# ScalarE start-up sequence of the first mixer block: the Sqrt warm-up activation and its source operand

A Trainium2 kernel in raw Bass, reviewed for correctness before it was run.

## The reference

~~~python
import math
import jax
import jax.numpy as jnp
from jax import lax
import numpy as np
D_MODEL = 1024
BATCH = 1
SEQ = 256
DEPTH = 2
N_A_LAYERS = DEPTH // 2
N_B_LAYERS = DEPTH - N_A_LAYERS
NORM_EPS = 1e-6
MEM_LEN = 256
MEM_HEADS = 4
MEM_HEAD_DIM = D_MODEL // 8
MEM_WIDTH = MEM_HEADS * MEM_HEAD_DIM
SSD_HEAD_DIM = 64
SSD_INNER = 3 * D_MODEL // 2
SSD_HEADS = SSD_INNER // SSD_HEAD_DIM
SSD_GROUPS = 4
SSD_STATE = 128
CONV_WIDTH = 4
SSD_CHUNK = 128
DT_MIN = 1e-3
DT_MAX = 1e-1
CONV_CH = SSD_INNER + 2 * SSD_GROUPS * SSD_STATE
A_IN_WIDTH = SSD_INNER + CONV_CH + SSD_HEADS + MEM_WIDTH
A_MIX_WIDTH = SSD_INNER + MEM_WIDTH
HEAD_DIM = 64
Q_HEADS = D_MODEL // HEAD_DIM
KV_HEADS = 4
WINDOW = 128
ATTN_BLOCK = 128
ROT_DIM = HEAD_DIM // 4
ROPE_THETA = 500000.0
Q_WIDTH = Q_HEADS * HEAD_DIM
KV_WIDTH = KV_HEADS * HEAD_DIM
B_MIX_WIDTH = Q_WIDTH + MEM_WIDTH
N_EXPERT_GROUPS = 4
EXPERTS_PER_GROUP = 8
N_EXPERTS = N_EXPERT_GROUPS * EXPERTS_PER_GROUP
TOP_K_IN_GROUP = 2
D_EXPERT = D_MODEL // 2
kernel_name = 'yoco_ssd_swa_sink_memory_hmoe'
def rms_norm(x, w):
    xf = x.astype(jnp.float32)
    y = xf * lax.rsqrt(jnp.mean(xf * xf, axis=-1, keepdims=True) + NORM_EPS)
    return (y * w.astype(jnp.float32)).astype(x.dtype)
def partial_rope(x, positions):
    half = ROT_DIM // 2
    inv_freq = ROPE_THETA ** (-2.0 * jnp.arange(half, dtype=jnp.float32) / ROT_DIM)
    ang = positions.astype(jnp.float32)[:, None] * inv_freq[None, :]
    cos = jnp.cos(ang)[None, :, None, :]
    sin = jnp.sin(ang)[None, :, None, :]
    xf = x.astype(jnp.float32)
    x1, x2, rest = xf[..., :half], xf[..., half:ROT_DIM], xf[..., ROT_DIM:]
    out = jnp.concatenate([x1 * cos - x2 * sin, x2 * cos + x1 * sin, rest], axis=-1)
    return out.astype(x.dtype)
def memory_cross_attention(q, mem, norm_w, w_kv):
    bsz, s, _ = q.shape
    m = mem.shape[1]
    kv = (rms_norm(mem, norm_w) @ w_kv).reshape(bsz, m, 2, MEM_HEADS, MEM_HEAD_DIM)
    k, v = kv[:, :, 0], kv[:, :, 1]
    qh = q.reshape(bsz, s, MEM_HEADS, MEM_HEAD_DIM)
    scores = jnp.einsum('bshd,bmhd->bhsm', qh, k, preferred_element_type=jnp.float32) * (MEM_HEAD_DIM ** -0.5)
    p = jax.nn.softmax(scores, axis=-1).astype(v.dtype)
    return jnp.einsum('bhsm,bmhd->bshd', p, v).reshape(bsz, s, MEM_WIDTH)
def causal_depthwise_conv(x, w, b):
    out = lax.conv_general_dilated(
        x, w[:, None, :].astype(x.dtype), window_strides=(1,),
        padding=((CONV_WIDTH - 1, 0),), dimension_numbers=('NWC', 'WIO', 'NWC'),
        feature_group_count=x.shape[-1])
    return out + b.astype(x.dtype)
def ssd_chunked_scan(x, dt, a, bmat, cmat):
    bsz, s = x.shape[0], x.shape[1]
    nc = s // SSD_CHUNK
    r = SSD_HEADS // SSD_GROUPS
    def to_chunks(t):
        return jnp.moveaxis(t.reshape(bsz, nc, SSD_CHUNK, *t.shape[2:]), 1, 0)
    xdt = (x * dt[..., None]).reshape(bsz, s, SSD_GROUPS, r, SSD_HEAD_DIM)
    adt = (dt * a).reshape(bsz, s, SSD_GROUPS, r)
    causal = jnp.tril(jnp.ones((SSD_CHUNK, SSD_CHUNK), dtype=bool))[None, :, :, None, None]
    def step(state, inp):
        xc, ac, bc, cc = inp
        acum = jnp.cumsum(ac, axis=1)
        seg = acum[:, :, None] - acum[:, None, :]
        decay = jnp.exp(jnp.where(causal, seg, -jnp.inf))
        cb = jnp.einsum('blgn,bsgn->blsg', cc, bc)
        y_diag = jnp.einsum('blsgr,bsgrp->blgrp', cb[..., None] * decay, xc)
        y_off = jnp.einsum('blgn,bgrpn->blgrp', cc, state) * jnp.exp(acum)[..., None]
        a_last = acum[:, -1]
        to_end = jnp.exp(a_last[:, None] - acum)
        new_state = state * jnp.exp(a_last)[..., None, None] + jnp.einsum(
            'bsgn,bsgrp->bgrpn', bc, xc * to_end[..., None])
        return new_state, y_diag + y_off
    state0 = jnp.zeros((bsz, SSD_GROUPS, r, SSD_HEAD_DIM, SSD_STATE), jnp.float32)
    _, y = lax.scan(step, state0, (to_chunks(xdt), to_chunks(adt), to_chunks(bmat), to_chunks(cmat)))
    return jnp.moveaxis(y, 0, 1).reshape(bsz, s, SSD_HEADS, SSD_HEAD_DIM)
def ssd_memory_mixer(h, mem, norm_w, in_w, conv_w, conv_b, dt_bias, a_log, d_skip, gnorm_w, out_w, mem_norm_w, mem_w_kv):
    bsz, s, _ = h.shape
    f32 = jnp.float32
    proj = rms_norm(h, norm_w) @ in_w
    z, xbc, dt, q_mem = jnp.split(proj, [SSD_INNER, SSD_INNER + CONV_CH, SSD_INNER + CONV_CH + SSD_HEADS], axis=-1)
    xbc = jax.nn.silu(causal_depthwise_conv(xbc, conv_w, conv_b))
    xs, bm, cm = jnp.split(xbc, [SSD_INNER, SSD_INNER + SSD_GROUPS * SSD_STATE], axis=-1)
    xs = xs.astype(f32).reshape(bsz, s, SSD_HEADS, SSD_HEAD_DIM)
    dt = jax.nn.softplus(dt.astype(f32) + dt_bias.astype(f32))
    a = -jnp.exp(a_log.astype(f32))
    y = ssd_chunked_scan(xs, dt, a,
                         bm.astype(f32).reshape(bsz, s, SSD_GROUPS, SSD_STATE),
                         cm.astype(f32).reshape(bsz, s, SSD_GROUPS, SSD_STATE))
    y = y + d_skip.astype(f32)[:, None] * xs
    y = y.reshape(bsz, s, SSD_INNER) * jax.nn.silu(z.astype(f32))
    yg = y.reshape(bsz, s, SSD_GROUPS, SSD_INNER // SSD_GROUPS)
    yg = yg * lax.rsqrt(jnp.mean(yg * yg, axis=-1, keepdims=True) + NORM_EPS)
    y = (yg.reshape(bsz, s, SSD_INNER) * gnorm_w.astype(f32)).astype(h.dtype)
    m = memory_cross_attention(q_mem, mem, mem_norm_w, mem_w_kv)
    return jnp.concatenate([y, m], axis=-1) @ out_w
def shared_kv(h, norm_w, w_kv, positions):
    bsz, s, _ = h.shape
    kv = (rms_norm(h, norm_w) @ w_kv).reshape(bsz, s, 2, KV_HEADS, HEAD_DIM)
    return partial_rope(kv[:, :, 0], positions), kv[:, :, 1]
def sliding_window_sink_attention(q, k, v, sinks):
    bsz, s = q.shape[0], q.shape[1]
    nblk = s // ATTN_BLOCK
    g = Q_HEADS // KV_HEADS
    f32 = jnp.float32
    qb = jnp.moveaxis(q.reshape(bsz, nblk, ATTN_BLOCK, KV_HEADS, g, HEAD_DIM), 1, 0)
    pad = ((0, 0), (ATTN_BLOCK, 0), (0, 0), (0, 0))
    kp, vp = jnp.pad(k, pad), jnp.pad(v, pad)
    t_idx = jnp.arange(ATTN_BLOCK)[:, None]
    s_idx = jnp.arange(2 * ATTN_BLOCK)[None, :]
    band = (s_idx > t_idx + ATTN_BLOCK - WINDOW) & (s_idx <= t_idx + ATTN_BLOCK)
    sink = sinks.astype(f32).reshape(KV_HEADS, g)[None, :, :, None]
    scale = HEAD_DIM ** -0.5
    def one_block(args):
        i, qi = args
        start = i * ATTN_BLOCK
        ki = lax.dynamic_slice_in_dim(kp, start, 2 * ATTN_BLOCK, axis=1)
        vi = lax.dynamic_slice_in_dim(vp, start, 2 * ATTN_BLOCK, axis=1)
        valid = band & (start - ATTN_BLOCK + s_idx >= 0)
        sc = jnp.einsum('bqhgd,bkhd->bhgqk', qi, ki, preferred_element_type=f32) * scale
        sc = jnp.where(valid, sc, -jnp.inf)
        mx = jnp.maximum(jnp.max(sc, axis=-1), sink)
        p = jnp.exp(sc - mx[..., None])
        denom = jnp.sum(p, axis=-1) + jnp.exp(sink - mx)
        return jnp.einsum('bhgqk,bkhd->bqhgd', (p / denom[..., None]).astype(vi.dtype), vi)
    out = lax.map(one_block, (jnp.arange(nblk), qb))
    return jnp.moveaxis(out, 0, 1).reshape(bsz, s, Q_WIDTH)
def swa_memory_mixer(h, k_sh, v_sh, mem, positions, norm_w, in_w, sinks, out_w, mem_norm_w, mem_w_kv):
    bsz, s, _ = h.shape
    proj = rms_norm(h, norm_w) @ in_w
    q, q_mem = jnp.split(proj, [Q_WIDTH], axis=-1)
    q = partial_rope(q.reshape(bsz, s, Q_HEADS, HEAD_DIM), positions)
    att = sliding_window_sink_attention(q, k_sh, v_sh, sinks)
    m = memory_cross_attention(q_mem, mem, mem_norm_w, mem_w_kv)
    return jnp.concatenate([att, m], axis=-1) @ out_w
def hierarchical_moe(h, norm_w, rg_w, rg_b, re_w, re_b, w_gate, w_up, w_down):
    bsz, s, d = h.shape
    f32 = jnp.float32
    xt = rms_norm(h, norm_w).reshape(-1, d)
    group_p = jax.nn.softmax((xt @ rg_w).astype(f32) + rg_b.astype(f32), axis=-1)
    g_w, g_idx = lax.top_k(group_p, 1)
    exp_logits = ((xt @ re_w).astype(f32) + re_b.astype(f32)).reshape(-1, N_EXPERT_GROUPS, EXPERTS_PER_GROUP)
    in_group = jnp.einsum('tg,tge->te', jax.nn.one_hot(g_idx[:, 0], N_EXPERT_GROUPS, dtype=f32), exp_logits)
    e_val, e_idx = lax.top_k(in_group, TOP_K_IN_GROUP)
    e_w = jax.nn.softmax(e_val, axis=-1) * g_w
    expert_id = g_idx * EXPERTS_PER_GROUP + e_idx
    gates = jnp.sum(jax.nn.one_hot(expert_id, N_EXPERTS, dtype=f32) * e_w[..., None], axis=1).astype(xt.dtype)
    out = jnp.zeros_like(xt)
    for e in range(N_EXPERTS):
        he = jax.nn.silu(xt @ w_gate[e]) * (xt @ w_up[e])
        out = out + gates[:, e:e + 1] * (he @ w_down[e])
    return out.reshape(bsz, s, d)
def setup_inputs(seed: int = 0) -> dict:
    key = jax.random.key(seed)
    ks = iter(jax.random.split(key, 40))
    f32 = jnp.float32
    d, na, nb = D_MODEL, N_A_LAYERS, N_B_LAYERS
    def nrm(shape, scale):
        return jax.random.normal(next(ks), shape, f32) * scale
    def gain(shape):
        return 1.0 + nrm(shape, 0.02)
    x = nrm((BATCH, SEQ, d), 1.0)
    mem = nrm((BATCH, MEM_LEN, d), 1.0)
    a_norm_w = gain((na, d))
    a_in_w = nrm((na, d, A_IN_WIDTH), d ** -0.5)
    a_conv_w = nrm((na, CONV_WIDTH, CONV_CH), CONV_WIDTH ** -0.5)
    a_conv_b = nrm((na, CONV_CH), 0.01)
    dt0 = jnp.exp(jax.random.uniform(next(ks), (na, SSD_HEADS), f32, math.log(DT_MIN), math.log(DT_MAX)))
    a_dt_bias = dt0 + jnp.log(-jnp.expm1(-dt0))
    a_a_log = jnp.log(jax.random.uniform(next(ks), (na, SSD_HEADS), f32, 1.0, 16.0))
    a_d_skip = gain((na, SSD_HEADS))
    a_gnorm_w = gain((na, SSD_INNER))
    a_out_w = nrm((na, A_MIX_WIDTH, d), A_MIX_WIDTH ** -0.5)
    kv_norm_w = gain((d,))
    w_kv = nrm((d, 2 * KV_WIDTH), d ** -0.5)
    b_norm_w = gain((nb, d))
    b_in_w = nrm((nb, d, B_MIX_WIDTH), d ** -0.5)
    b_sinks = nrm((nb, Q_HEADS), 0.5)
    b_out_w = nrm((nb, B_MIX_WIDTH, d), B_MIX_WIDTH ** -0.5)
    mem_norm_w = gain((DEPTH, d))
    mem_w_kv = nrm((DEPTH, d, 2 * MEM_WIDTH), d ** -0.5)
    ffn_norm_w = gain((DEPTH, d))
    router_group_w = nrm((DEPTH, d, N_EXPERT_GROUPS), d ** -0.5)
    router_group_b = nrm((DEPTH, N_EXPERT_GROUPS), 0.01)
    router_expert_w = nrm((DEPTH, d, N_EXPERTS), d ** -0.5)
    router_expert_b = nrm((DEPTH, N_EXPERTS), 0.01)
    w_gate = nrm((DEPTH, N_EXPERTS, d, D_EXPERT), d ** -0.5)
    w_up = nrm((DEPTH, N_EXPERTS, d, D_EXPERT), d ** -0.5)
    w_down = nrm((DEPTH, N_EXPERTS, D_EXPERT, d), D_EXPERT ** -0.5)
    final_norm_w = gain((d,))
    return {'x': x, 'mem': mem, 'a_norm_w': a_norm_w, 'a_in_w': a_in_w, 'a_conv_w': a_conv_w,
            'a_conv_b': a_conv_b, 'a_dt_bias': a_dt_bias, 'a_a_log': a_a_log, 'a_d_skip': a_d_skip,
            'a_gnorm_w': a_gnorm_w, 'a_out_w': a_out_w, 'kv_norm_w': kv_norm_w, 'w_kv': w_kv,
            'b_norm_w': b_norm_w, 'b_in_w': b_in_w, 'b_sinks': b_sinks, 'b_out_w': b_out_w,
            'mem_norm_w': mem_norm_w, 'mem_w_kv': mem_w_kv, 'ffn_norm_w': ffn_norm_w,
            'router_group_w': router_group_w, 'router_group_b': router_group_b,
            'router_expert_w': router_expert_w, 'router_expert_b': router_expert_b,
            'w_gate': w_gate, 'w_up': w_up, 'w_down': w_down, 'final_norm_w': final_norm_w}
def reference(x, mem, a_norm_w, a_in_w, a_conv_w, a_conv_b, a_dt_bias, a_a_log, a_d_skip,
              a_gnorm_w, a_out_w, kv_norm_w, w_kv, b_norm_w, b_in_w, b_sinks, b_out_w,
              mem_norm_w, mem_w_kv, ffn_norm_w, router_group_w, router_group_b,
              router_expert_w, router_expert_b, w_gate, w_up, w_down, final_norm_w):
    positions = jnp.arange(x.shape[1], dtype=jnp.int32)
    h = x
    k_sh = v_sh = None
    for layer in range(DEPTH):
        if layer < N_A_LAYERS:
            i = layer
            h = h + ssd_memory_mixer(h, mem, a_norm_w[i], a_in_w[i], a_conv_w[i], a_conv_b[i],
                                     a_dt_bias[i], a_a_log[i], a_d_skip[i], a_gnorm_w[i], a_out_w[i],
                                     mem_norm_w[layer], mem_w_kv[layer])
        else:
            j = layer - N_A_LAYERS
            if j == 0:
                k_sh, v_sh = shared_kv(h, kv_norm_w, w_kv, positions)
            h = h + swa_memory_mixer(h, k_sh, v_sh, mem, positions, b_norm_w[j], b_in_w[j],
                                     b_sinks[j], b_out_w[j], mem_norm_w[layer], mem_w_kv[layer])
        h = h + hierarchical_moe(h, ffn_norm_w[layer], router_group_w[layer], router_group_b[layer],
                                 router_expert_w[layer], router_expert_b[layer],
                                 w_gate[layer], w_up[layer], w_down[layer])
    return rms_norm(h, final_norm_w)
_drawn_inputs = setup_inputs
def setup_inputs(seed=0):
    import zlib
    import numpy as np
    out = dict(_drawn_inputs(seed))
    spreads = {}
    factors = {'kv_norm_w': 4.029,
     'b_norm_w': 8.0,
     'b_sinks': 38.834,
     'mem_norm_w': 4.036,
     'router_group_b': 4.23,
     'router_expert_b': 2.948,
     'final_norm_w': 9.728}
    for name, (base, spread) in spreads.items():
        noise = np.random.default_rng([zlib.crc32(name.encode()), seed]).standard_normal(out[name].shape)
        drawn = base * np.exp(spread * noise) if base else spread * noise
        out[name] = jnp.asarray(drawn.astype(out[name].dtype))
    for name, factor in factors.items():
        out[name] = (out[name] * factor).astype(out[name].dtype)
    return out
~~~

## The kernel before

This version read memory that it had not written, or went out of bounds:

~~~text
RuntimeError: Attempt to read data for sbuf tensor norm_ss (id: 9) accessed memory that's uninitialized
~~~

Parts that the change does not touch are left out, as marked.

~~~python
from contextlib import ExitStack
import numpy as np
import concourse.bass as bass
from concourse import mybir
F32 = mybir.dt.float32
I32 = mybir.dt.int32
ALU = mybir.AluOpType
ACT = mybir.ActivationFunctionType
X = mybir.AxisListType.X
P = 128
D = 1024
KD = D // P
SEQ = 256
NT = SEQ // P
EPS = 1e-6
SSD_HEADS, SSD_GROUPS, HP = 24, 4, 64
HG = SSD_HEADS // SSD_GROUPS
INNER = SSD_HEADS * HP
GW = INNER // SSD_GROUPS
CONV_CH = INNER + 2 * SSD_GROUPS * P
NCONV = CONV_CH // P
MEM_HEADS = 4
MEM_SCALE = float(P) ** -0.5
Q_HEADS, KV_HEADS, HD, HALF_ROT = 16, 4, 64, 8
ATT_SCALE = float(HD) ** -0.5
NG, EG = 4, 8
NE = NG * EG
DE = D // 2
NEG = -1e30
DT_ROWS = 32
GRAN = 2048
OWN, LATE = 11, 6
SLOTS = OWN + LATE
TOKS = 64
NBANK = 8
QUADS, IN_QUAD = 8, 4
WIDE = 4
OVER_ROUNDS = 4
FIRST_FIELDS = [("a_norm", KD), ("ones", P), ("conv_w", NCONV * 4), ("conv_b", NCONV), ("dt_w", KD * DT_ROWS), ("dt_sum", SSD_HEADS),
                ("dt_bias", SSD_HEADS), ("a_log", SSD_HEADS)]
FIELDS = FIRST_FIELDS + [
# ... lines 42 to 45 left out
FIRST_SMALL = sum(w for _, w in FIRST_FIELDS)
AT = {}
# ... lines 48 to 51 left out
SMALL = _n
TILES_A, TILES_B = 15, 7
# ... lines 54 to 57 left out
UNITS_OF = units_of()
NU = len(UNITS_OF)
SIDE = [NU - 4, NU - 2]
# ... lines 61 to 97 left out
LATE_A = [OWN + i for i in (4, 5, 0, 1, 2, 3)]
LATE_B = [OWN + i for i in (4, 0, 1, 2, 3, 5)]
JOB_AT = place_jobs()
JOB_OF = {at: job for job, at in JOB_AT.items()}
FIRST_JOBS = SLOTS
FIRST_TILES = 2
KEPT = [JOB_AT["mixer", B0 + n, half][0] for n in range(FIRST_TILES) for half in range(2)]
OVER_SLOTS = [slot for slot in range(SLOTS) if slot not in KEPT]
# ... lines 106 to 115 left out
class Core:
    def __init__(self, nc, ins, out, ctx):
# ... lines 118 to 120 left out
        self.xs = self.sb("xs", NT * D)
        self.norm_ss = self.sb("norm_ss", 8)
        self.norm_r = self.sb("norm_r", 8)
        self.pos = self.sb("pos", NT * NE)
        self.over = self.sb("over", NT * NE)
        self.gates = self.sb("gates", NT * NE)
        self.counts = self.sb("counts", NE)
        self.most = ctx.enter_context(nc.sbuf_tensor("most", [P, 1], I32))
        self.quad_at = ctx.enter_context(nc.sbuf_tensor("quad_at", [P, QUADS], I32))
        self.banks = [ctx.enter_context(nc.psum_tensor(f"bank{i}", [P, 512], F32)) for i in range(NBANK)]
# ... lines 131 to 138 left out
    def sb(self, name, n, ctx=None):
        return (ctx or self.ctx).enter_context(self.nc.sbuf_tensor(name, [P, n], F32))
# ... lines 141 to 143 left out
    def sem(self, name):
        return self.ctx.enter_context(self.nc.semaphore(name))
# ... lines 146 to 283 left out
class Norm:
    def __init__(self, c, src, at, by_act, by_dve, xs=None):
        self.c, self.src, self.by_act, self.by_dve = c, cut(src, t=NT), by_act, by_dve
        self.xs = cut((c.xs if xs is None else xs)[:, :], t=NT)
        self.ss, self.r = ([v[:, at + t:at + t + 1] for t in range(NT)] for v in (c.norm_ss, c.norm_r))
    def warm(self, act):
        act.activation(self.c.norm_r[:, 6:7], self.c.norm_ss[:, 4:5], ACT.Sqrt)
    def act(self, act, t, steps=3):
        act.activation(self.xs[:, t, :], self.src[:, t, :], ACT.Square, accum_out=self.ss[t]).then_inc(self.by_act, 1)
        act.wait_ge(self.by_dve, steps * t + 1)
        act.activation(self.r[t], self.ss[t], ACT.Sqrt).then_inc(self.by_act, 1)
    def dve(self, dve, t):
        dve.wait_ge(self.by_act, 2 * t + 1)
# ... lines 297 to 308 left out
class Router:
    UNITS = [("out", 0), ("out", 1), ("x2T", 0), ("x2T", 1), ("out", 2), ("router", 0), ("out", 3), ("x2T", 2), ("x2T", 3),
             ("router", 1), ("places", 0)]
    SEMS = "h_new n2_act n2_dve x2T_act x2T_dve rw_ready rt_dve rt_act counted"
    KINDS = ("x2T", "router", "places")
    LOGITS, GROUP_LOGITS, MASK, TOP_TWO, PLACES = 2, 5, 21, 22, 34
    def __init__(self, c, U, s, layer, xnT, work):
        self.c, self.U, self.s, self.layer, self.xnT = c, U, s, layer, xnT
        self.ss, self.r = ([v[:, 4 + t:5 + t] for t in range(NT)] for v in (c.norm_ss, c.norm_r))
        w = [NT * (NG + NE), NT * NG, NT * NG] + [NT * NE] * 5 + [NT] * 3 + [NT * NG] * 7
        (self.lg, self.ge, self.g1, self.eq, self.o1, self.o2, self.l2, self.mask, self.gm, self.gi, self.gs, self.m1, self.m2, self.i_,
# ... lines 320 to 329 left out
    def act(self, act, key):
        c, U, s = self.c, self.U, self.s
        kind, i = key
        if kind == "x2T" and i % 2 == 0:
# ... lines 334 to 339 left out
            act.wait_ge(s["n2_dve"], 2 * t + 1)
            act.activation(self.r[t], self.ss[t], ACT.Sqrt).then_inc(s["n2_act"], 1)
            act.wait_ge(s["n2_dve"], 2 * t + 2)
            act.activation(xs.rearrange("q (k p) -> q p k", k=KD), h.rearrange("q (p k) -> q p k", k=KD), ACT.Copy,
# ... lines 344 to 349 left out
    def pe(self, pe, key):
# ... lines 351 to 366 left out
        else:
            pe.wait_ge(s["rt_dve"], self.MASK)
            m = cut(self.mask, t=NT)
            pe.matmul(out[:, 0:NE], c.f("tri"), m[:, 0, :], start=True, stop=True)
            pe.matmul(out[:, NE:2 * NE], c.f("ones"), m[:, 0, :], start=True, stop=False)
            pe.matmul(out[:, NE:2 * NE], c.f("tri"), m[:, 1, :], start=False, stop=True).then_inc(c.units_done, 1)
            counts = U.bank(("out", 0))[:, 0:NE]
            pe.matmul(counts, c.f("ones"), m[:, 0, :], start=True, stop=False)
            pe.matmul(counts, c.f("ones"), m[:, 1, :], start=False, stop=True).then_inc(s["counted"], 1)
    def dve(self, dve, key):
        c, U, s = self.c, self.U, self.s
# ... lines 378 to 403 left out
            if used_next:
                dve.wait_ge(s["rt_dve"], n[0])
        dve.wait_ge(s["rt_dve"], self.LOGITS)
        by = lambda v: v.rearrange("p (t g e) -> p t g e", t=NT, g=NG)
        lg = cut(self.lg, t=NT)[:, :, NG:].rearrange("p t (g e) -> p t g e", g=NG)
        lg_group, index4 = cut(self.lg, t=NT)[:, :, 0:NG], spread_mid(c.f("index8", 0, NG), NT)
        per_group = lambda v: spread_last(v, EG).rearrange("p (t g) e -> p t g e", t=NT)
        index8 = c.f("index8").rearrange("p (a b e) -> p a b e", a=1, b=1).broadcast_to([P, NT, NG, EG])
        eq, o1, o2, l2 = by(self.eq), by(self.o1), by(self.o2), by(self.l2)
        group, ge, g1 = lg_group, cut(self.ge, t=NT), cut(self.g1, t=NT)
        step(dve.tensor_reduce(self.gm, group, X, ALU.max), False)
        step(dve.tensor_reduce(cut(self.m1, t=NT), lg, X, ALU.max), False)
        dve.wait_ge(s["rt_dve"], n[0] - 1)
        step(dve.tensor_tensor(ge, group, spread_last(self.gm, NG), ALU.subtract), False)
        assert n[0] == self.GROUP_LOGITS
        dve.wait_ge(s["rt_dve"], n[0] - 1)
        step(dve.tensor_tensor(eq, lg, per_group(self.m1), ALU.is_ge), False)
        step(dve.tensor_tensor(g1, group, spread_last(self.gm, NG), ALU.is_ge), False)
        dve.wait_ge(s["rt_dve"], n[0] - 1)
        step(dve.tensor_tensor(eq, eq, index8, ALU.mult), False)
        dve.wait_ge(s["rt_dve"], n[0] - 1)
        step(dve.tensor_tensor(g1, g1, index4, ALU.mult), False)
        dve.wait_ge(s["rt_dve"], n[0] - 1)
        step(dve.tensor_reduce(cut(self.i_, t=NT), eq, X, ALU.min), False)
        dve.wait_ge(s["rt_dve"], n[0] - 1)
        step(dve.tensor_reduce(self.gi, g1, X, ALU.min), False)
        dve.wait_ge(s["rt_dve"], n[0] - 1)
        step(dve.tensor_tensor(o1, index8, per_group(self.i_), ALU.is_equal), False)
        dve.wait_ge(s["rt_dve"], n[0] - 1)
        step(dve.tensor_tensor(g1, index4, spread_last(self.gi, NG), ALU.is_equal), False)
        dve.wait_ge(s["rt_dve"], n[0] - 1)
        step(dve.scalar_tensor_tensor(out=l2, in0=o1, scalar=NEG, in1=lg, op0=ALU.mult, op1=ALU.add))
        step(dve.tensor_reduce(cut(self.m2, t=NT), l2, X, ALU.max))
        step(dve.tensor_tensor(eq, l2, per_group(self.m2), ALU.is_ge))
        step(dve.tensor_tensor(eq, eq, index8, ALU.mult))
        step(dve.tensor_reduce(cut(self.i_, t=NT), eq, X, ALU.min))
        step(dve.tensor_tensor(o2, index8, per_group(self.i_), ALU.is_equal))
        step(dve.tensor_tensor(eq, o1, o2, ALU.add))
        step(dve.tensor_tensor(by(self.mask), eq, per_group(self.g1), ALU.mult), False)
        assert n[0] == self.MASK
        step(dve.tensor_tensor(self.dd, self.m2, self.m1, ALU.subtract), False)
        assert n[0] == self.TOP_TWO
        dve.wait_ge(s["rt_act"], 1)
        step(dve.tensor_reduce(self.gs, cut(self.ge, t=NT), X, ALU.add))
        step(dve.reciprocal(self.gs, self.gs), False)
        dve.wait_ge(s["rt_act"], 2)
        step(dve.tensor_scalar(self.w2, self.ed, 1.0, None, ALU.add))
        step(dve.reciprocal(self.w1, self.w2))
        step(dve.tensor_tensor(cut(self.w1, t=NT), cut(self.w1, t=NT), spread_last(self.gs, NG), ALU.mult))
        step(dve.tensor_tensor(self.w2, self.w1, self.ed, ALU.mult))
        step(dve.tensor_tensor(o1, o1, per_group(self.w1), ALU.mult), False)
        step(dve.tensor_tensor(o2, o2, per_group(self.w2), ALU.mult))
        step(dve.tensor_tensor(eq, o1, o2, ALU.add))
        step(dve.tensor_tensor(by(c.gates[:, :]), eq, per_group(self.g1), ALU.mult), False)
        key = ("places", 0)
        U.wait_done(dve, key)
        step(dve.tensor_tensor(c.pos[:, :], U.bank(key)[:, 0:NT * NE], self.mask, ALU.mult), False)
        dve.wait_ge(s["counted"], 1)
        step(dve.tensor_copy(c.counts[:, :], U.bank(("out", 0))[:, 0:NE]), False)
        assert n[0] == self.PLACES
def mixer_a(c):
    ctx = ExitStack()
    g = c.ins
    names = ("x_act x_dve xT_ev dt_dve dt_act conv_dve conv_act z_ev q_ev m_act m_dve memT_ev mk_ev mv_ev xtok_ev bt_ev "
             "ac_dve ac_act cb_dve seg_dve exp_act m_dve2 pool_x st_ev y_dve sm_max sm_dve sm_act pt_ev pv_ev g_act g_dve yT_act yT_dve "
             "out_tile mem1_dve xw_ev sq_dve rb_dve rb_act xn_dve dtp_ev acT_ev acum_stored " + Router.SEMS)
    s = c.sems("mixer", names)
    ld_first, ld_small = c.sem("ld_first"), c.sem("ld_small")
    ld_xT = [c.sem(f"ld_xT{half}") for half in range(2)]
    e_loaded = [c.sem(f"e_loaded{i}") for i in range(4)]
    acum_rows = c.nc.dram_tensor("acum_rows", (NT * SSD_HEADS, P), F32).ap()
    ld_x, ld_mem = ([c.sem(f"ld_{n}{t}") for t in range(NT)] for n in ("x", "mem"))
    with ctx:
        sb = lambda name, n: c.sb("a_" + name, n, ctx)
        xbcT = sb("xbcT", NCONV * SEQ)
        zs, xtok, xdt, xd, bt, memnT, mkT, mv = c.carve_late(NT * INNER, NT * INNER, 2 * GW, 2 * GW, 512, KD * SEQ, 1024, 1024)
        xdt, xd = ([v[:, i * GW:(i + 1) * GW] for i in range(2)] for v in (xdt, xd))
        xnT = sb("xnT", KD * SEQ)
        mem = memnT
        qT = sb("qT", 1024)
        mT = qT
        acc = sb("acc", 3 * SEQ)
        E = [c.xs[:, GW * i:GW * i + GW] for i in range(4)]
        yt = c.xs[:, 4 * GW:5 * GW]
        cbm2 = sb("cbm", 2 * P)
        cbm = [cbm2[:, P * i:P * i + P] for i in range(2)]
        xw = [acc[:, i * GW:(i + 1) * GW] for i in range(2)]
        sq = xw
        xT, xTw, rb = c.memT1, c.xs, cbm2
        squares, raw, dtT = xbcT[:, 8 * SEQ:16 * SEQ], [xbcT[:, (16 + i) * SEQ:(17 + i) * SEQ] for i in range(4)], xbcT[:, 15 * SEQ:16 * SEQ]
        acT = qT[0:NT * SSD_HEADS, 0:P]
        state, ex, pTs = xbcT[:, 0:4 * GW], [xbcT[:, 4 * GW + 512 * i:4 * GW + 512 * i + 512] for i in range(2)], xbcT[:, 4 * GW + 1024:4 * GW + 1536]
        yT = xbcT[:, 0:12 * SEQ]
        dtb = [sb(f"dt{i}", 2 * SSD_HEADS) for i in range(6)]
        dtx, t_, s_, s2, dt, adt = dtb
        ea, eac, toend, acum = sb("ea", 24), sb("eac", 24), sb("toend", 24), sb("acum", 48)
        smc = sb("smc", 64)
        gss = sb("gss", 8)
        steps = [(ch, gr) for ch in range(NT) for gr in range(SSD_GROUPS)]
        order = [("conv", 0), ("conv", 1), ("ss", 0), ("conv", 2), ("conv", 3), ("dtp", 0), ("conv", 4), ("dt", 0)]
        order += [("conv", j) for j in range(5, NCONV)]
        order += [("z", 0), ("xtok", 0), ("xtok", 1), ("xtok", 2), ("bt", 0), ("ac", 0), ("acT", 0), ("z", 1), ("xtok", 3), ("xtok", 4), ("xtok", 5)]
        order += [("z", 2)] + [("memT", i) for i in range(4)] + [("z", 3), ("z", 4)]
        between = [[("z", 5)], [("q", 0)], [("q", 1)], [("q", 2), ("q", 3)], [("mk", 0)], [("mv", 0), ("sc", 0)], [("mv", 1), ("pT", 0)],
                   [("mk", 1), ("pv", 0), ("sc", 1)], [("mk", 2), ("pT", 1), ("sc", 2)]]
        for i in range(len(steps) + 1):
            if i < 8:
                order += [("cb", i), ("A", 2 * i), ("A", 2 * i + 1)]
            order += between[i]
            if i >= 1:
                order += [("st", i - 1)] if i <= 4 else [("yo", i - 5)]
                order += [("yd", i - 1)]
        order += [("mk", 3), ("pv", 1), ("pT", 2), ("sc", 3), ("pv", 2), ("outm", 0), ("pT", 3), ("outm", 1), ("pv", 3), ("outm", 2), ("outm", 3)]
        order += [("yT", i) for i in range(8)] + Router.UNITS
        holds = {("outm", h): [("out", i) for i in range(4)] for h in range(4)}
        def conv_done(i):
            return 5 * min(i, 4) + 4 * max(i - 4, 0)
        def freed(kind, i):
            if kind in Router.KINDS:
                return Router.freed(s, kind, i)
            if kind == "yT":
                return s["yT_dve" if i % 2 else "yT_act"], i // 2 + 1 if i % 2 else 3 * (i // 2) + 3
            return {"ss": (s["rb_dve"], 1), "dtp": (s["dtp_ev"], 1), "dt": (s["dt_dve"], 1), "conv": (s["conv_dve"], conv_done(i + 1)), "acT": (s["acT_ev"], 1),
                    "xtok": (s["xtok_ev"], i + 1), "bt": (s["bt_ev"], 1), "ac": (s["ac_dve"], 2), "z": (s["z_ev"], i + 1),
                    "q": (s["q_ev"], i + 1), "memT": (s["mem1_dve"], i + 1), "mk": (s["mk_ev"], i + 1),
                    "mv": (s["mv_ev"], i + 1), "cb": (s["cb_dve"], i + 1),
                    "sc": (s["sm_act"], 2 * i + 2), "pT": (s["pt_ev"], i + 1), "pv": (s["pv_ev"], i + 1),
                    "st": (s["st_ev"], i + 1), "yo": (s["y_dve"], 8 + 4 * i + 1),
                    "yd": (s["y_dve"], 2 * i + 1 if i < 4 else 8 + 4 * (i - 4) + 2),
                    "out": (s["h_new"], i + 1)}[kind]
        pe_order = [key for key in order if key[0] != "A"]
        U = Units(c, pe_order, freed, holds)
        R = Router(c, U, s, 0, xnT, acc)
        def tile_used(n):
            if n < 5:
                return c.units_done, U.at["conv", 4 * n + 3] + 1
            if n < 8:
                return c.units_done, U.at["z", 2 * (n - 5) + 1] + 1
            last = {8: ("q", 3), 9: ("mk", 3), 10: ("mv", 1)}
            if n in last:
                return c.units_done, U.at[last[n]] + 1
            if n < 14:
                return s["out_tile"], n - 10
            return c.units_done, U.at["out", 3] + 1
        def heads(ap, n=HG):
            return cut(ap, h=n)
        mem_norm = Norm(c, mem, 2, s["m_act"], s["m_dve"])
        squares_at = {("yd", 5): [0, 1, 2], ("yd", 6): [3, 4], ("yd", 7): [5], ("outm", 0): [6, 7]}
        experts = Experts(c, 0)
        late_free = [U.at["yT", 7]] * 4 + [U.at["mk", 3], U.at["pv", 3]]
        block = ctx.enter_context(c.nc.Block())
        @block.sync
        def _(sp):
            sp.dma_start(c.small[:, 0:FIRST_SMALL], g["small"][:, 0:FIRST_SMALL]).then_inc(ld_first, 16)
            for half in range(2):
                at = slice(4 * half * SEQ, 4 * (half + 1) * SEQ)
                sp.dma_start(xT[:, at], g["xT"][:, at]).then_inc(ld_xT[half], 16)
                c.load_mixer_half(sp, 0, half)
            sp.dma_start(c.small[:, FIRST_SMALL:], g["small"][:, FIRST_SMALL:]).then_inc(ld_small, 16)
            for n in range(1, 5):
                c.load_mixer_tile(sp, n)
            for t in range(NT):
                sp.dma_start(cut(mem, t=NT)[:, t, :], g["mem"][0, t * P:(t + 1) * P, :]).then_inc(ld_mem[t], 16)
            for t in range(NT):
                sp.dma_start(cut(c.h, t=NT)[:, t, :], g["x"][0, t * P:(t + 1) * P, :]).then_inc(ld_x[t], 16)
            for n in range(5, TILES_A):
                for half in range(2):
                    prev = before(("mixer", n, half))
                    if prev:
                        sp.wait_ge(*tile_used(prev[1]))
                    c.load_mixer_half(sp, n, half)
            for job in expert_jobs(0)[:FIRST_JOBS]:
                prev, slot = before(job), JOB_AT[job][0]
                if prev:
                    sp.wait_ge(*tile_used(prev[1]))
                else:
                    sp.wait_ge(c.units_done, late_free[slot - OWN] + 1)
                c.load_job(sp, job, experts.job_source(job, [0]))
        @block.scalar
        def _(act):
            act.activation(c.norm_r[:, 6:7], c.norm_ss[:, 4:5], ACT.Sqrt)
            act.wait_ge(ld_first, 16)
            for k in range(KD):
                act.wait_ge(ld_xT[k // 4], 16)
                act.activation(cut(xTw, k=KD)[:, k, :], cut(xT, k=KD)[:, k, :], ACT.Copy, scale=c.f("a_norm", k, k + 1)).then_inc(s["xw_ev"], 1)
            def load_decays(st):
                for i in (2 * st, 2 * st + 1):
                    ch, gr = steps[st]
                    row = SSD_HEADS * ch + HG * gr + 3 * (i % 2)
                    rows = acum_rows[row:row + 3, :].rearrange("(o r) l -> o (r l)", o=1)
                    act.dma_start(E[i % 4][:, :], rows.broadcast_to([P, GW])).then_inc(e_loaded[i % 4], 16)
            for key in order:
                kind, i = key
                if kind in ("out",) + Router.KINDS:
                    R.act(act, key)
                    continue
                if key in squares_at:
                    act.wait_ge(c.units_done, U.at["st", 3] + 1)
                    for st in squares_at[key]:
                        act.wait_ge(s["y_dve"], 2 * st + 2 if st < 4 else 8 + 4 * (st - 4) + 4)
                        if st >= 2:
                            act.wait_ge(s["g_act"], st - 1)
                        act.activation(sq[st % 2], cut(zs, t=NT)[:, st // 4, GW * (st % 4):GW * (st % 4) + GW], ACT.Square,
                                       accum_out=gss[:, st:st + 1]).then_inc(s["g_act"], 1)
                if key == ("outm", 1):
                    act.wait_ge(s["g_dve"], 1)
                    act.activation(gss[:, :], gss[:, :], ACT.Sqrt).then_inc(s["g_act"], 1)
                if kind == "outm":
                    continue
                bank = U.bank(key) if kind != "A" else None
                if kind == "ss":
                    act.wait_ge(s["rb_dve"], 1)
                    act.activation(rb[:, :], rb[:, :], ACT.Sqrt).then_inc(s["rb_act"], 1)
                elif kind == "dtp":
                    U.wait_done(act, key)
                    act.activation(dtT, bank[:, 0:SEQ], ACT.Copy).then_inc(s["dtp_ev"], 1)
                    act.wait_ge(ld_small, 16)
                elif kind == "acT":
                    U.wait_done(act, key)
                    act.activation(acT, bank[0:NT * SSD_HEADS, 0:P], ACT.Copy).then_inc(s["acT_ev"], 1)
                    act.wait_ge(s["acT_ev"], 1)
                    act.dma_start(acum_rows, acT).then_inc(s["acum_stored"], 16)
                elif kind == "memT":
                    U.wait_done(act, key)
                    if i == 0:
                        act.wait_ge(s["m_dve"], 6)
                    for kk in range(2):
                        k = 2 * i + kk
                        act.activation(cut(memnT, k=KD)[:, k, :], bank[:, kk * 256:(kk + 1) * 256], ACT.Copy,
                                       scale=c.f("mem_norm0", k, k + 1)).then_inc(s["memT_ev"], 1)
                    if i == 3:
                        act.wait_ge(s["acum_stored"], 16)
                        for st in range(2):
                            load_decays(st)
                elif kind == "dt":
                    act.wait_ge(s["dt_dve"], 2)
                    act.activation(t_[:, :], t_[:, :], ACT.Exp, scale=-1.0).then_inc(s["dt_act"], 1)
                    act.activation(ea[:, :], c.f("a_log"), ACT.Exp).then_inc(s["dt_act"], 1)
                elif kind == "conv":
                    act.wait_ge(s["conv_dve"], conv_done(i + 1))
                    act.activation(cut(xbcT, j=NCONV)[:, i, :], cut(acc, b=3)[:, i % 3, :], ACT.Silu).then_inc(s["conv_act"], 1)
                elif kind == "z":
                    U.wait_done(act, key)
                    act.activation(cut(zs, t=NT)[:, i % 2, 512 * (i // 2):512 * (i // 2) + 512], bank[:, :], ACT.Silu).then_inc(s["z_ev"], 1)
                elif kind == "xtok":
                    U.wait_done(act, key)
                    act.activation(cut(xtok, t=NT)[:, i // 3, 512 * (i % 3):512 * (i % 3) + 512], bank[:, :], ACT.Copy).then_inc(s["xtok_ev"], 1)
                elif kind == "bt":
                    U.wait_done(act, key)
                    act.activation(bt[:, :], bank[:, :], ACT.Copy).then_inc(s["bt_ev"], 1)
                elif kind == "ac":
                    act.wait_ge(s["ac_dve"], 2)
                    act.activation(eac[:, :], acum[:, 24:48], ACT.Exp).then_inc(s["ac_act"], 1)
                    act.activation(toend[:, :], toend[:, :], ACT.Exp).then_inc(s["ac_act"], 1)
                elif kind == "q":
                    U.wait_done(act, key)
                    act.activation(cut(qT, h=4)[:, i, :], bank[:, 0:256], ACT.Copy).then_inc(s["q_ev"], 1)
                elif kind == "mk":
                    U.wait_done(act, key)
                    act.activation(cut(mkT, h=4)[:, i, :], bank[:, 0:256], ACT.Copy).then_inc(s["mk_ev"], 1)
                elif kind == "mv":
                    U.wait_done(act, key)
                    act.activation(cut(mv, m=2)[:, i, :], bank[:, :], ACT.Copy).then_inc(s["mv_ev"], 1)
                elif kind == "A":
                    act.wait_ge(s["seg_dve"], 3 * i + 3)
                    act.activation(E[i % 4][:, :], E[i % 4][:, :], ACT.Exp).then_inc(s["exp_act"], 1)
                elif kind == "st":
                    U.wait_done(act, key)
                    act.activation(cut(state, g=4)[:, i, :], bank[:, 0:GW], ACT.Copy).then_inc(s["st_ev"], 1)
                elif kind == "sc":
                    U.wait_done(act, key)
                    act.wait_ge(s["sm_max"], 2 * i + 2)
                    for t in range(NT):
                        act.activation(cut(ex[i % 2], t=NT)[:, t, :], cut(bank, t=NT)[:, t, :], ACT.Exp, scale=MEM_SCALE,
                                       bias=smc[:, 16 + 2 * i + t:17 + 2 * i + t],
                                       accum_out=smc[:, 32 + 2 * i + t:33 + 2 * i + t]).then_inc(s["sm_act"], 1)
                elif kind == "pT":
                    U.wait_done(act, key)
                    act.activation(pTs, bank[:, :], ACT.Copy).then_inc(s["pt_ev"], 1)
                elif kind == "pv":
                    U.wait_done(act, key)
                    act.activation(cut(mT, h=4)[:, i, :], bank[:, 0:256], ACT.Copy).then_inc(s["pv_ev"], 1)
                elif kind == "yT" and i % 2 == 0:
                    U.wait_done(act, key)
                    for b in range(3):
                        j = 3 * (i % 4) + b
                        act.activation(cut(yT, t=NT)[:, i // 4, j * P:(j + 1) * P], bank[:, b * P:(b + 1) * P], ACT.Copy,
                                       scale=c.f("gnorm", j, j + 1)).then_inc(s["yT_act"], 1)
                elif kind == "yd" and i < 6:
                    U.wait_done(act, key)
                    load_decays(i + 2)
                if key == ("z", 0):
                    act.wait_ge(c.units_done, U.at["conv", 3] + 1)
                    for t in range(NT):
                        act.wait_ge(ld_mem[t], 16)
                        mem_norm.act(act, t)
        @block.gpsimd
        def _(pool):
            n = [0]
            def step(ins):
                n[0] += 1
                ins.then_inc(s["pool_x"], 1)
            pool.wait_ge(ld_small, 16)
            R.pool_weights(pool)
            pool.wait_ge(s["dt_dve"], 17)
            pool.wait_ge(s["ac_act"], 2)
            pool.wait_ge(s["conv_act"], NCONV)
            for st, (ch, gr) in enumerate(steps):
                pool.wait_ge(s["xtok_ev"], 3 * ch + 3)
                if st >= 2:
                    pool.wait_ge(c.units_done, U.at["yd", st - 2] + 1)
                    pool.wait_ge(s["y_dve"], 2 * (st - 2) + 1 if st - 2 < 4 else 8 + 4 * (st - 6) + 3)
                x = cut(xtok, t=NT)[:, ch, GW * gr:GW * gr + GW]
                step(pool.tensor_tensor(heads(xdt[st % 2][:, :]), heads(x),
                                        spread_last(cut(dt, t=NT)[:, ch, HG * gr:HG * gr + HG], HP), ALU.mult))
                if ch == 0:
                    pool.wait_ge(s["pool_x"], n[0])
                    step(pool.tensor_tensor(heads(xw[st % 2][:, :]), heads(xdt[st % 2][:, :]),
                                            spread_last(toend[:, HG * gr:HG * gr + HG], HP), ALU.mult))
                step(pool.tensor_tensor(heads(xd[st % 2][:, :]), heads(x),
                                        spread_last(c.f("d_skip", HG * gr, HG * gr + HG), HP), ALU.mult))
        def pool_done(st, what):
            base = 3 * st if st < 4 else 12 + 2 * (st - 4)
            return base + {"xdt": 1, "xw": 2, "xd": 3 if st < 4 else 2}[what]
        @block.tensor
        def _(pe):
            pe.wait_ge(ld_first, 16)
            for key in pe_order:
                kind, i = key
                if kind == "outm":
                    memory_rows(c, pe, U, s, mT, TILES_A - 4, i)
                    continue
                out = U.bank(key)
                if kind != "out":
                    U.wait_free(pe, key)
                if key == ("conv", 0):
                    for k in range(KD):
                        if k % 4 == 0:
                            c.wait_job(pe, ("mixer", 0, k // 4))
                        pe.wait_ge(s["xw_ev"], k + 1)
                        ins = pe.matmul(out[:, 0:256], c.cols_at(0, k)[:, 0:P], cut(xTw, k=KD)[:, k, :], start=(k == 0), stop=(k == KD - 1))
                    ins.then_inc(c.units_done, 1)
                elif kind == "ss":
                    pe.wait_ge(s["sq_dve"], 2)
                    project(c, pe, out[:, 0:256], lambda k: c.f("ones"), lambda k: cut(squares, k=KD)[:, k, :])
                elif kind == "memT":
                    if i == 0:
                        pe.wait_ge(s["m_dve"], 6)
                        pe.wait_ge(ld_small, 16)
                    norm_T_units(c, pe, out, i)
                elif kind == "dtp":
                    pe.wait_ge(s["xn_dve"], 2)
                    for k in range(KD):
                        q = DT_ROWS * (k % 4)
                        ins = pe.matmul(out[q:q + DT_ROWS, 0:SEQ], cut(c.f("dt_w"), k=KD)[:, k, :], cut(xnT, k=KD)[:, k, :],
                                        start=(k < 4), stop=(k >= 4))
                    ins.then_inc(c.units_done, 1)
                elif kind == "dt":
                    pe.wait_ge(s["dtp_ev"], 1)
                    for t in range(NT):
                        ins = pe.matmul(out[:, 24 * t:24 * t + 24], cut(dtT, t=NT)[:, t, :], c.f("dt_sum"), start=True, stop=True)
                    ins.then_inc(c.units_done, 1)
                elif kind in ("conv", "q", "mk"):
# ... lines 767 to 788 left out
                elif kind == "ac":
                    pe.wait_ge(s["dt_dve"], 17)
                    for ch in range(NT):
                        pe.matmul(out[:, 24 * ch:24 * ch + 24], c.f("tri"), cut(adt, t=NT)[:, ch, :], start=True, stop=True)
                    pe.matmul(out[:, 48:72], c.f("ones"), cut(adt, t=NT)[:, 0, :], start=True, stop=True).then_inc(c.units_done, 1)
                elif kind == "acT":
                    pe.matmul(out[0:NT * SSD_HEADS, 0:P], adt[:, :], c.f("tri"), start=True, stop=True).then_inc(c.units_done, 1)
# ... lines 796 to 979 left out
class Experts:
    MAIN = ("pick gated gathered xg_ready silu_done hid_ready turned turned_ready down_done gates_turned gates_ready y_ready "
            "scattered ordered side_done side_ev")
    OVER = ("pick gated gathered xg_ready gu_done silu_done hid_ready turned turned_ready down_done gates_turned gates_ready "
            "y_ready scattered gu0_loaded gu1_loaded down0_loaded down1_loaded")
    PAIRS = NE // 2
    ORDERED = 13
# ... lines 987 to 1048 left out
    def block(self):
        c, layer, s, o = self.c, self.layer, self.s, self.o
        jobs = expert_jobs(layer)
        with c.nc.Block() as block:
# ... lines 1053 to 1077 left out
            def _(dve):
# ... lines 1079 to 1084 left out
                def pick(u):
                    T = UNITS_OF[u][2]
# ... lines 1087 to 1090 left out
                def gated(u):
                    T = UNITS_OF[u][2]
# ... lines 1093 to 1326 left out
def mixer_b(c):
# ... lines 1328 to 1330 left out
    with ExitStack() as ctx:
# ... lines 1332 to 1345 left out
        NA = len(parts)
# ... lines 1347 to 1368 left out
        U = Units(c, order, freed, holds, first=4)
        R = Router(c, U, s, 1, xnT, sb("work", 512))
        ss, rr = c.norm_ss[:, 0:NT], c.norm_r[:, 0:NT]
        def tile_used(n):
            last = [("q", 1), ("kv", 1), ("q", 3), ("qm", 3)]
# ... lines 1374 to 1408 left out
        def _(act):
            act.activation(c.norm_r[:, 6:7], c.norm_ss[:, 4:5], ACT.Sqrt)
            for key in order:
                kind, i = key
# ... lines 1413 to 1418 left out
                if kind == "xT":
# ... lines 1420 to 1424 left out
                    if i == 3:
# ... lines 1426 to 1429 left out
                        act.wait_ge(s["x_dve"], 1)
                        act.activation(rr, ss, ACT.Sqrt).then_inc(s["x_act"], 1)
                        act.wait_ge(s["x_dve"], 2)
                elif kind == "as":
# ... lines 1434 to 1636 left out
def final_norm(c):
    s = c.sems("final", "h_whole act dve done")
    stored = [c.sem(f"stored{t}") for t in range(NT)]
    w = c.memT1[:, 0:D]
    ss, r = ([v[:, t:t + 1] for t in range(NT)] for v in (c.norm_ss, c.norm_r))
    with c.nc.Block() as block:
        @block.sync
# ... lines 1644 to 1650 left out
        def _(act):
            act.activation(c.norm_r[:, 6:7], c.norm_ss[:, 4:5], ACT.Sqrt)
            for t in range(NT):
                act.wait_ge(s["h_whole"], 2 * t + 2)
                act.activation(cut(c.xs[:, :], t=NT)[:, t, :], cut(c.h, t=NT)[:, t, :], ACT.Square, accum_out=ss[t]).then_inc(s["act"], 1)
                act.wait_ge(s["dve"], 2 * t + 1)
                act.activation(r[t], ss[t], ACT.Sqrt).then_inc(s["act"], 1)
        @block.vector
        def _(dve):
# ... lines 1660 to 1681 left out
INPUTS = ["x", "mem", "a_in_w", "a_out_w", "w_kv", "b_in_w", "b_out_w", "mem_w_kv", "w_gate", "w_up", "w_down", "final_norm_w"]
def pack_small(v):
# ... lines 1684 to 1693 left out
    put("tri", i[:, None] <= i[None, :])
    put("ones", 1.0)
    put("iota", 1 + np.arange(SEQ)[None, :])
    put("band_prev", np.where(i[None, :] > i[:, None], 0.0, NEG))
# ... lines 1698 to 1723 left out
    put("dt_sum", np.tile(np.eye(DT_ROWS)[:, 0:SSD_HEADS], (P // DT_ROWS, 1)))
    return a
def kernel(**inputs):
# ... lines 1727 to 1733 left out
    for name, a in arrays.items():
        aps[name] = nc.dram_tensor(f"in_{name}", a.shape, mybir.dt.from_np(a.dtype), kind="ExternalInput").ap()
    out = nc.dram_tensor("out", (1, SEQ, D), F32, kind="ExternalOutput").ap()
# ... lines 1737 to 1740 left out
~~~

## The change

The first ScalarE activation of `mixer_a` is a dummy Sqrt, issued so that the square-root table is resident before the input norm needs it. It now takes its operand from the `ones` field of the packed small constants instead of the unfilled `norm_ss` scratch. It therefore comes after the wait on `ld_first`, the DMA that brings those constants in. The result goes to the spare column `norm_r[:, 6:7]`, and the rest of the pipeline stays as it was.

~~~diff
--- before.py
+++ after.py
@@ -580,10 +580,10 @@
                     sp.wait_ge(c.units_done, late_free[slot - OWN] + 1)
                 c.load_job(sp, job, experts.job_source(job, [0]))
         @block.scalar
         def _(act):
-            act.activation(c.norm_r[:, 6:7], c.norm_ss[:, 4:5], ACT.Sqrt)
             act.wait_ge(ld_first, 16)
+            act.activation(c.norm_r[:, 6:7], c.f("ones", 0, 1), ACT.Sqrt)
             for k in range(KD):
                 act.wait_ge(ld_xT[k // 4], 16)
                 act.activation(cut(xTw, k=KD)[:, k, :], cut(xT, k=KD)[:, k, :], ACT.Copy, scale=c.f("a_norm", k, k + 1)).then_inc(s["xw_ev"], 1)
             def load_decays(st):
~~~

## The check

The check is the build for the chip, then a run in the instruction-level simulator with its race detector on. The run must end, and the outputs must be finite and agree with the reference within bounds. The ways it can end:

A. it passes
B. a data race: two accesses to the same memory (SBUF, PSUM or DRAM) that nothing orders, a PSUM bank conflict among them
C. a semaphore race: a wait that different increments can meet, or an increment or clear that is not ordered with a wait and can change what the wait sees
D. deadlock or hang: instructions wait on each other for ever, whether the build finds the cycle, the simulator stops, or the run times out
E. NaN or inf turns up in an output or on the way
F. wrong values: finite, but they differ from the reference by more than the check allows
G. a read of memory that was never written or still holds another tile's data, or an access out of bounds
H. the build refuses the kernel: no space, an operand or instruction that the hardware rules do not allow, or a check of the builder such as low-precision accumulation
I. the chip stops the program with an error

## The review, before the run

**The changed lines.** `ones` is in `FIRST_FIELDS`, so it lies inside `small[:, 0:FIRST_SMALL]`. The first SP DMA fills that range and adds 16 to `ld_first`. ScalarE now runs `act.wait_ge(ld_first, 16)` before reading `c.f("ones", 0, 1)`. The operand is [128, 1] F32 and the output is [128, 1] F32. The reported uninitialised read is closed here, and sqrt(1) is finite.

**Column 6 of `norm_r`.** `mem_norm` uses columns 2 and 3, `Router` uses 4 and 5, and `mixer_b` and `final_norm` use 0 and 1. No visible code reads column 6. Its repeated writes come from ScalarE in separate blocks.

**The remaining warm-ups.** `mixer_b` and `final_norm` still read `norm_ss[:, 4:5]`. `Router` with t = 0 owns that column and uses it during `mixer_a`, before either read. No call of `Norm.warm` appears in the ScalarE body of `mixer_a`, which is shown whole. These look safe.

**What the old failure concealed.** The faulty read was the first ScalarE instruction, so the earlier run says nothing about the rest of the start-up. That part needs tracing.

- ScalarE makes `xTw` from `xT` with `scale=c.f("a_norm", k, k + 1)`. This applies the norm weight but not the per-token 1/rms.
- PE runs `("conv", 0)` on `xTw`, waiting for `xw_ev` from 1 to 8. Its bank therefore holds an un-normalised projection laid out [channel, token].
- The per-token factor is `rb`. PE's `ss` unit sums the squares, DVE evacuates them (`rb_dve` 1), and ScalarE takes the root under `kind == "ss"` and adds `rb_act`. No other Sqrt in `mixer_a` serves the input norm.
- `conv_done` counts 5 DVE steps for each of convs 0 to 3 and 4 for later ones. Together with the four `raw` buffers, this indicates one multiply by `rb` plus four taps. The factor varies by token and the convolution shifts tokens, so the multiply must come before the taps and the Silu.

**ScalarE program order.** The list starts `order = [("conv", 0), ("conv", 1), ("ss", 0), ...`, and ScalarE walks it with `for key in order`. Its first key executes `act.wait_ge(s["conv_dve"], conv_done(i + 1))`, which is a wait for 5. The Sqrt of `rb` comes two keys later.

The resulting cycle has three links:
1. ScalarE waits at conv 0 for `conv_dve` to reach 5.
2. DVE cannot finish conv 0 without a valid `rb`, so it needs `rb_act` to reach 1.
3. `rb_act` is incremented only by the ScalarE instruction queued behind that wait.

PE does not break the cycle. With eight banks it can run conv 0, conv 1 and `ss`, and DVE can raise `rb_dve` to 1, but ScalarE never reaches the Sqrt. The eight `xw_ev` copies do not help, since they precede the loop and carry no rms factor. The DVE body is not shown. If it skipped the wait on `rb_act`, the outcome would be a race or wrong values rather than a pass.

The warm-up also suggests that Sqrt is expected to be the first table function on ScalarE. In the present order two Silu activations come before it.

**Other places checked.**
- The decay path stores `acT`, waits for `acum_stored` at 16, then loads `E` with one semaphore per buffer.
- The squares into `gss` fill all eight columns before its Sqrt.
- `cut(state, g=4)` is written four times by `st`, and the squares of z wait for `("st", 3)`.
- The builder has no new shape or dtype to refuse.

The place that deserves the least trust is the order of `("conv", 0)`, `("conv", 1)` and `("ss", 0)` as ScalarE consumes it.

Chances: A 0.24, B 0.05, C 0.02, D 0.59, E 0.01, F 0.03, G 0.04, H 0.01, I 0.01.

Forecast: D

## The result

The version deadlocked.

~~~text
DeadlockException: Deadlock detected!
simulate(): machine quiescent with 46 timeline(s) still parked — deadlock:
  core 0 I-1321: parked on SemWait { wait: SyncWait { sync_type: semaphore, id: 159, ant_name: Some("mixer_rb_act"), wait_mode: sem_ge_imm, wait_value: Some(1), wait_reg: None }, receive_overhead_ns: 7 }
  core 0 I-1323: parked on DeviceAcquire { device: Engine { engine: DVE, component: WAIT_STAGE }, role: OTHER, parts: DeviceParts { mask: 65535, mode: 0 } }
  core 0 I-164: parked on SemWait { wait: SyncWait { sync_type: semaphore, id: 125, ant_name: Some("mixer_conv_dve"), wait_mode: sem_ge_imm, wait_value: Some(5), wait_reg: None }, receive_overhead_ns: 8 }
  core 0 I-166: parked on DeviceAcquire { device: Engine { engine: Activation, component: WAIT_STAGE }, role: OTHER, parts: DeviceParts { mask: 65535, mode: 0 } }
  core 0 I-168: parked on DeviceAcquire { device: Engine { engine: Activation, component: WAIT_STAGE }, role: OTHER, parts: DeviceParts { mask: 65535, mode: 0 } }
  core 0 I-170: parked on DeviceAcquire { device: Engine { engine: Activation, component: WAIT_STAGE }, role: OTHER, parts: DeviceParts { mask: 65535, mode: 0 } }
  core 0 I-172: parked on DeviceAcquire { device: Engine { engine: Activation, component: WAIT_STAGE }, role: OTHER, parts: DeviceParts { mask: 65535, mode: 0 } }
  core 0 I-174: parked on DeviceAcquire { device: Engine { engine: Activation, component: WAIT_STAGE }, role: OTHER, parts: DeviceParts { mask: 65535, mode: 0 } }
  core 0 I-176: parked on DeviceAcquire { device: Engine { engine: Activation, component: WAIT_STAGE }, role: OTHER, parts: DeviceParts { mask: 65535, mode: 0 } }
  core 0 I-451: parked on SemWait { wait: SyncWait { sync_type: semaphore, id: 123, ant_name: Some("mixer_dt_dve"), wait_mode: sem_ge_imm, wait_value: Some(17), wait_reg: None }, receive_overhead_ns: 8 }
  core 0 I-551: parked on DeviceAcquire { device: Engine { engine: PE, component: WAIT_STAGE }, role: OTHER, parts: DeviceParts { mask: 65535, mode: 0 } }
  core 0 I-551: parked on SemWait { wait: SyncWait { sync_type: semaphore, id: 160, ant_name: Some("mixer_xn_dve"), wait_mode: sem_ge_imm, wait_value: Some(2), wait_reg: None }, receive_overhead_ns: 29 }
  core 0 I-552: parked on DeviceAcquire { device: Engine { engine: PE, component: WAIT_STAGE }, role: OTHER, parts: DeviceParts { mask: 65535, mode: 0 } }
  core 0 I-553: parked on DeviceAcquire { device: Engine { engine: PE, component: WAIT_STAGE }, role: OTHER, parts: DeviceParts { mask: 65535, mode: 0 } }
[cut]
~~~

## The repair

A later version passed the same check. Against the failing version:

~~~diff
--- before.py
+++ after.py
@@ -580,18 +580,20 @@
                     sp.wait_ge(c.units_done, late_free[slot - OWN] + 1)
                 c.load_job(sp, job, experts.job_source(job, [0]))
         @block.scalar
         def _(act):
             act.wait_ge(ld_first, 16)
             act.activation(c.norm_r[:, 6:7], c.f("ones", 0, 1), ACT.Sqrt)
             for k in range(KD):
                 act.wait_ge(ld_xT[k // 4], 16)
                 act.activation(cut(xTw, k=KD)[:, k, :], cut(xT, k=KD)[:, k, :], ACT.Copy, scale=c.f("a_norm", k, k + 1)).then_inc(s["xw_ev"], 1)
+            act.wait_ge(s["rb_dve"], 1)
+            act.activation(rb[:, :], rb[:, :], ACT.Sqrt).then_inc(s["rb_act"], 1)
             def load_decays(st):
                 for i in (2 * st, 2 * st + 1):
                     ch, gr = steps[st]
                     row = SSD_HEADS * ch + HG * gr + 3 * (i % 2)
                     rows = acum_rows[row:row + 3, :].rearrange("(o r) l -> o (r l)", o=1)
                     act.dma_start(E[i % 4][:, :], rows.broadcast_to([P, GW])).then_inc(e_loaded[i % 4], 16)
             for key in order:
                 kind, i = key
                 if kind in ("out",) + Router.KINDS:
@@ -605,22 +607,19 @@
                             act.wait_ge(s["g_act"], st - 1)
                         act.activation(sq[st % 2], cut(zs, t=NT)[:, st // 4, GW * (st % 4):GW * (st % 4) + GW], ACT.Square,
                                        accum_out=gss[:, st:st + 1]).then_inc(s["g_act"], 1)
                 if key == ("outm", 1):
                     act.wait_ge(s["g_dve"], 1)
                     act.activation(gss[:, :], gss[:, :], ACT.Sqrt).then_inc(s["g_act"], 1)
                 if kind == "outm":
                     continue
                 bank = U.bank(key) if kind != "A" else None
-                if kind == "ss":
-                    act.wait_ge(s["rb_dve"], 1)
-                    act.activation(rb[:, :], rb[:, :], ACT.Sqrt).then_inc(s["rb_act"], 1)
-                elif kind == "dtp":
+                if kind == "dtp":
                     U.wait_done(act, key)
                     act.activation(dtT, bank[:, 0:SEQ], ACT.Copy).then_inc(s["dtp_ev"], 1)
                     act.wait_ge(ld_small, 16)
                 elif kind == "acT":
                     U.wait_done(act, key)
                     act.activation(acT, bank[0:NT * SSD_HEADS, 0:P], ACT.Copy).then_inc(s["acT_ev"], 1)
                     act.wait_ge(s["acT_ev"], 1)
                     act.dma_start(acum_rows, acT).then_inc(s["acum_stored"], 16)
                 elif kind == "memT":
~~~

## Which parts matter

Each of these was run through the same check:

- only the part of the repair at lines 589 to 589 (from `def load_decays(st):`) of the failing version: failed with a data race ("RaceCondition: Single-core race (core 0) / READ(a_cbm) without proper synchronization with prior op WRITE(a_cbm) which is Activation instruction #13, but this READ is only synchronized with Activation instructions through #10. / Prior Instruction I-170 : ACT Activation wait:S[mixer_rb_dve]>=1 out=[dt.float32@a_cbm_set:[[256, 128], [1, 256]]] in=[dt.float32@a_cbm_set:[[256, 128], [1, 256]], 0, 1, 0] func=ActivationFunctionType.Sqrt  update:S[mixer_rb_act]++1")
- only the part of the repair at lines 614 to 617 (from `if kind == "ss":`) of the failing version: deadlocked, as before

## Why

**The fault.** ScalarE waits for a result that VectorE can only produce after a later ScalarE instruction. The lines behind it are the ScalarE loop `for key in order:`, the list head `order = [("conv", 0), ("conv", 1), ("ss", 0), ...`, and the branch `if kind == "ss":` that holds the only Sqrt of `rb`.

**Code order on ScalarE.**
1. The warm-up and the eight `xTw` copies come first, and none of them waits for VectorE.
2. The loop then takes `("conv", 0)` and runs `act.wait_ge(s["conv_dve"], conv_done(i + 1))`. Here `conv_done(1)` = 5·min(1, 4) + 4·max(−3, 0) = 5.
3. `("conv", 1)` follows.
4. Only then comes `("ss", 0)`, whose Sqrt adds one to `rb_act`.

**Code order on VectorE.** Its body in `mixer_a` is left out. The message shows I-1321 parked on `mixer_rb_act` at 1, with I-1323 behind it in the DVE wait stage. That wait therefore stands before `conv_dve` reaches 5.

**The cycle.** I-164 is parked on `mixer_conv_dve` at 5, and the Activation instructions behind it are held in the wait stage. The waiter at `("conv", 0)` needs VectorE. VectorE needs `rb_act`, whose one increment sits two keys later in the ScalarE queue.

The other parked waits are consequences. PE stands at `xn_dve` 2, the wait of its `dtp` unit. In `pe_order` that unit comes after `conv` 0 to 3 and `ss`, so PE had passed `ss`. The wait for `dt_dve` 17 fits the GPSIMD line `pool.wait_ge(s["dt_dve"], 17)`, because PE had not reached `ac`.

**The change under review.** It closed the uninitialised read and plays no part in the cycle. The cycle uses only lines that the diff leaves alone, so it was already in the text before. The earlier run stopped at the uninitialised read.

**The repair.** It moves the wait for `rb_dve` and the Sqrt of `rb` to a place after the eight copies and before the loop. There the wait can be met, since PE needs only the copies (`xw_ev` up to 8) from ScalarE on its way to `ss`. The position after the copies matters. Placed before them, ScalarE would wait for `rb_dve` while PE's `("conv", 0)`, which precedes `ss`, waited for `xw_ev` (not run).

The part runs show that both halves are needed:
- **The insertion alone** ended in a data race on `a_cbm`, which is `rb`. ScalarE's activations count as warm-up 1, copies 2 to 9, new Sqrt 10, two conv Silus 11 and 12, and the old Sqrt 13. This matches the message. The read was ordered through #10, and the leftover second Sqrt, #13, wrote the buffer again. That #13 is named as a prior write indicates that ScalarE had got past both conv waits. The second root could also have spoiled the values (not run).
- **The removal alone** deadlocked as before. With it, no line shown adds to `rb_act`.

Together they cure the fault, because the order of the engines can now be satisfied and the root is taken once.

**Not settled.** The exact VectorE line that waits for `rb_act`, and the value of `conv_dve` when the machine stopped, are not shown.

## On a chip

A chip should hang here too (not run). The Trainium skill's "Debugging Trainium Hangs" gives an unsatisfiable set of semaphore waits as a cause of kernel hangs, and its "PSUM — Partial Sum Buffer" says that the ScalarE and VectorE queues are strict FIFO, so the later Sqrt could not overtake the parked Silu.

## The review in hindsight

The review was right in both letter and cause. The deciding step was to walk ScalarE's queue key by key: "Its first key executes `act.wait_ge(s["conv_dve"], conv_done(i + 1))`, which is a wait for 5. The Sqrt of `rb` comes two keys later." The message shows exactly that wait for 5 and the VectorE wait for `rb_act` at 1.

The review also declined to treat the earlier run as evidence for anything after the first ScalarE instruction. That sent it into lines the diff does not touch.

The VectorE side was inferred from `conv_done`'s five steps and the `raw` buffers. The run confirms the wait on `rb_act`, but not the split into one multiply and four taps.

One tension is in the chances, although the hidden VectorE body called for some reserve. The review argued that without the wait on `rb_act` the result "would be a race or wrong values rather than a pass", yet it gave A 0.24. On its own argument little was left for a pass.

## What to carry to other kernels

When a fix removes a failure at the start of an engine's program, review what follows as code that has never run, because the earlier stop may have hidden a later fault. For each wait in an in-order queue, find the instruction that meets it, then check that nothing it needs is queued behind that wait on the same engine. When a producing instruction is moved earlier, delete the old copy as well: here the insertion alone raced and the removal alone deadlocked.
